# A change to a kernel

A Trainium2 kernel in Tile for eight cores. Each change is traced through the code before it is run; then its result is given, and at the end why.

## The inputs

From the reference program:

~~~python
D_MODEL = 1024
BATCH = 1
SEQ = 256
DEPTH = 2
POOL_WINDOWS = (2, 4, 8, 16)
POOL_GROUP_DIM = D_MODEL // 8
POOL_WIDTH = POOL_GROUP_DIM * len(POOL_WINDOWS)
ATTN_HEADS = 8
ATTN_HEAD_DIM = 64
ATTN_WIDTH = ATTN_HEADS * ATTN_HEAD_DIM
DILATED_BRANCHES = ((128, 1), (512, 4), (2048, 16))
ATTN_BLOCK = 128
EVEN_IN_WIDTH = POOL_WIDTH + 3 * ATTN_WIDTH
MIX_WIDTH = POOL_WIDTH + ATTN_WIDTH
SSM_EXPAND = 2
SSM_INNER = SSM_EXPAND * D_MODEL
SSM_HEAD_DIM = 64
SSM_HEADS = SSM_INNER // SSM_HEAD_DIM
SSM_GROUPS = 8
SSM_STATE = 128
SSM_CONV = 4
SSM_CHUNK = 128
SSM_CONV_DIM = SSM_INNER + 2 * SSM_GROUPS * SSM_STATE
SSM_IN_WIDTH = SSM_INNER + SSM_CONV_DIM + SSM_HEADS
PEER_HEADS = 8
PEER_N_KEYS = 128
PEER_N_EXPERTS = PEER_N_KEYS * PEER_N_KEYS
PEER_KEY_DIM = 256
PEER_HALF = PEER_KEY_DIM // 2
PEER_TOPK = 16
PEER_TOKEN_BLOCK = 128
PEER_V_SCALE = PEER_HEADS ** -0.5
N_EVEN = (DEPTH + 1) // 2
N_ODD = DEPTH // 2
EPS = 1e-6
~~~

The reference program's inputs, by name, type and shape, before any split over the cores:

~~~text
x: bfloat16 [1, 256, 1024]
attn_norm: bfloat16 [2, 1024]
ffn_norm: bfloat16 [2, 1024]
even_w_in: bfloat16 [1, 1024, 2048]
pool_w: bfloat16 [1, 4, 128, 128]
pool_scale: bfloat16 [1, 512]
q_gain: bfloat16 [1, 64]
k_gain: bfloat16 [1, 64]
even_w_out: bfloat16 [1, 1024, 1024]
ssm_w_in: bfloat16 [1, 1024, 6176]
conv_w: bfloat16 [1, 4, 4096]
conv_b: bfloat16 [1, 4096]
dt_bias: bfloat16 [1, 32]
a_log: bfloat16 [1, 32]
d_skip: bfloat16 [1, 32]
gate_gain: bfloat16 [1, 2048]
ssm_w_out: bfloat16 [1, 2048, 1024]
peer_w_q: bfloat16 [2, 1024, 2048]
peer_sub_keys: bfloat16 [2, 2, 128, 128]
peer_u: bfloat16 [2, 16384, 1024]
peer_v: bfloat16 [2, 16384, 1024]
~~~

## The kernel

This version passes the check below. Parts that the changes do not touch are left out, as marked.

~~~python
import numpy as np
import ml_dtypes
from concourse import mybir
import concourse.bass as bass
AX = ("core_a", "core_b", "hbm")
BF = mybir.dt.bfloat16
FH = mybir.dt.float16
F32 = mybir.dt.float32
I32 = mybir.dt.int32
OP = mybir.AluOpType
ACT = mybir.ActivationFunctionType
ALL = [list(range(8))]
EPS = 1e-6
ENGS = {mybir.EngineType.PE, mybir.EngineType.Activation, mybir.EngineType.DVE, mybir.EngineType.Pool, mybir.EngineType.SP}
DBG = None
def input_shard_spec():
    return {
        "pool_w": (None, ("core_a", "core_b"), "hbm", None),
        "pool_scale": (None, ("core_a", "core_b")),
        "dt_bias": (None, AX),
        "a_log": (None, AX),
        "d_skip": (None, AX),
# ... lines 23 to 28 left out
def _tables():
    q = np.arange(128)[:, None]
    k = np.arange(128)[None, :]
    bias = np.zeros((8, 128, 384), np.float32)
    for h in range(8):
        slope = 2.0 ** (-(h + 1))
        for b, (q0, k0) in enumerate(((0, 0), (128, 0), (128, 128))):
# ... lines 36 to 38 left out
            cnt += (d >= 0) & (d % 16 == 0)
            bias[h, :, b * 128:(b + 1) * 128] = np.where(cnt > 0, -slope * d + np.log(np.maximum(cnt, 1)), -1e30)
    pm = np.zeros((8, 128, 384), np.float16)
    for c in range(8):
# ... lines 43 to 61 left out
    ctab = np.concatenate([
        np.ascontiguousarray(cbf.astype(ml_dtypes.bfloat16)).reshape(128, -1).view(np.uint16),
        c16.reshape(128, -1).view(np.uint16),
        np.ascontiguousarray(ioi).view(np.uint16)], axis=1)
    htab = np.concatenate([bias.view(np.uint16), pm.view(np.uint16)], axis=2)
    return np.ascontiguousarray(ctab), np.ascontiguousarray(htab)
def kernel(tc, ins, outs):
    nc = tc.nc
    V, A, P, T, SP = nc.vector, nc.scalar, nc.gpsimd, nc.tensor, nc.sync
# ... lines 71 to 75 left out
    with ExitStack() as es:
# ... lines 77 to 80 left out
        def acc(shape=(128, 512), dt=F32):
            return psA.tile(list(shape), dt, name="acc", tag="acc")
        def mmt(shape=(128, 512), dt=F32):
            return psB.tile(list(shape), dt, name="mmt", tag="mmt")
# ... lines 85 to 88 left out
        rA = [pr.tile([128, 1024], FH, name=f"rA{i}") for i in range(4)]
        rH = [[pr.tile([128, 8, 128], FH, name=f"rH{i}{a}") for a in range(2)] for i in range(3)]
        rO = [pr.tile([128, 1024], BF, name=f"rO{i}") for i in range(2)]
        rI = [pr.tile([128, 48], FH, name=f"rI{i}") for i in range(4)]
        rG = [pr.tile([128, 8, 256], FH, name=f"rG{i}") for i in range(2)]
        shared = rA + rH[0] + rH[1] + rH[2] + rO + rI + rG
        cc = es.enter_context(tc.collective(replica_groups=ALL, shared_outs=[t[:] for t in shared], sems=40))
        semi = iter(cc.sems)
        trig = {}
        SYNC = mybir.DependencyInfo(mybir.DependencyClass.Sync, mybir.DependencyReason.DATA)
        def xfer(name, dst, src, **kw):
            s = next(semi)
            inc = cc.remote_dma_broadcast_einops(dst, src, remote_sem=s, **kw)
            trig[name] = cc.last_trigger
            cc.wait_inc(s, inc, acquire=[dst])
        def gate(dma, name):
            if name:
                t = trig[name] if isinstance(name, str) else name
                tc.add_manual_dep(dma.ins, getattr(t, "ins", t).name, SYNC, reason="dma turn")
        es.enter_context(tc.manual_schedule(engines=ENGS))
        def phase(name):
            cm = tc.sbuf_pool(name=name, bufs=1, reuse_waits="tile")
            return cm, cm.__enter__()
        m0cm, m0 = phase("m0")
        g3 = pw.tile([128, 3, 8], BF, name="g3")
        gA0 = m0.tile([128, 8], BF, name="gA0")
        ct = pw.tile([128, 384 + 768 + 256], mybir.dt.uint16, name="ct")
        idt = pw.tile([128, 128], mybir.dt.uint16, name="idt")
        xt = [m0.tile([128, 1024], BF, name=f"xt{a}") for a in range(2)]
# ... lines 118 to 120 left out
        A.dma_start(out=gA0[:], in_=ins["attn_norm"][0].rearrange("(p k) -> p k", k=8))
        A.preload_act_table_set("natural_log_exp_and_others")
        w0 = m0.tile([128, 8, 4, 64], BF, name="w0")
        w0src = ins["even_w_in"][0].rearrange("(p k) (s e) -> p (k s) e", k=8, s=4)
# ... lines 125 to 127 left out
        vrB = pw.tile([32, 128], BF, name="vrB")
# ... lines 129 to 142 left out
        ht = m0.tile([128, 1152], mybir.dt.uint16, name="ht")
# ... lines 144 to 146 left out
        pwt = m0.tile([64, 128], BF, name="pwt")
        SP.dma_start(out=pwt[:], in_=ins["pool_w"][0, 0])
        wo_g = m0.tile([128, 1024], BF, name="wo_g")
        SP.dma_start(out=wo_g[:], in_=ins["even_w_out"][0, bass.ds((pid // 2) * 128, 128), :])
        wo_h = m0.tile([128, 1024], BF, name="wo_h")
        SP.dma_start(out=wo_h[64:128, :], in_=ins["even_w_out"][0, bass.ds(pid * 64 + 512, 64), :])
        xo = m0.tile([32, 1024], BF, name="xo")
# ... lines 154 to 158 left out
        UT = {}
        VV = {}
        lands = {}
        def load_u(layer, j0, n, g, land=None, dve=True):
            t = None
            if land is not None:
                t = lands.get((layer, land))
                if t is None:
                    t = lands[layer, land] = puv.tile([128, 4, 1024], BF, name=f"v{land}", tag=f"v{land}")
            off = (j0 - 6) % 4 if layer == 0 else j0 % 4
            for i in range(0, n, 2):
                if land is None:
                    t = pu.tile([128, 2, 1024], BF, name="un", tag="un")
                o = off + i if land is not None else 0
                gi = g[i // 2] if isinstance(g, list) else g
                if dve:
                    src = ins["peer_u"][layer, (j0 + i) * 128:(j0 + i + 2) * 128].rearrange("(e p) (b c) -> b p e c", p=32, b=4)
                    for b in range(4):
                        gate(SP.dma_start(out=t[32 * b:32 * b + 32, o:o + 2].rearrange("p j (e c) -> p (j e) c", e=4), in_=src[b]), gi)
                else:
                    src = ins["peer_u"][layer].rearrange("(j p) d -> p j d", p=128)
                    gate(SP.dma_start(out=t[:, o:o + 2], in_=src[:, j0 + i:j0 + i + 2]), gi)
                for q in range(2):
                    u_tiles[layer, j0 + i + q] = (t, o + q)
        def load_v(layer, q, g):
            src = ins["peer_v"][layer].rearrange("(j p) d -> p j d", p=128)
            v_ = puv.tile([128, 4, 1024], BF, name=f"v{q}", tag=f"v{q}")
            gate(SP.dma_start(out=v_[:], in_=src[:, 4 * q:4 * q + 4]), g)
            VV[layer, q] = v_
        pend = []
        def fill_pe(layer, n):
            for _ in range(n):
# ... lines 191 to 194 left out
                if j % 4 == 0:
                    UT[layer, j // 4] = puv.tile([128, 4, 8, 128], BF, name=f"ut{j // 4}", tag=f"ut{j // 4}")
                pt = psT.tile([128, 8, 128], BF, name="pt", tag="pt")
# ... lines 198 to 203 left out
        def fill_dve(layer, n):
            for _ in range(n):
                j = u_next[layer]
                u_next[layer] += 1
                if j % 4 == 0:
                    UT[layer, j // 4] = puv.tile([128, 4, 8, 128], BF, name=f"ut{j // 4}", tag=f"ut{j // 4}")
                un, uj = u_tiles[layer, j]
                src = un[:, uj].bitcast(F32).rearrange("p (e i q) -> p q e i", e=4, q=4)
                V.transpose(UT[layer, j // 4][:, j % 4].rearrange("p k e -> p (k e)").bitcast(F32).rearrange("p (q e i) -> p q e i", q=4, e=4), src)
        def ut(layer, j, k):
            t = UT[layer, j // 4][:, j % 4]
            if (layer, j) in u_pe:
                return t[:, k]
            return t.rearrange("p k e -> p (k e)").rearrange("p (q e h) -> p q h e", q=4, h=2)[:, k // 2, k % 2]
        def fill_ev(eng):
            for e in eng:
                if not pend:
                    return
                dst, pt = pend.pop(0)
                if e == "A":
                    A.copy(dst, pt[:])
                else:
                    V.tensor_copy(dst, pt[:])
        def fill(layer, n, eng="AV"):
            for i in range(n):
                fill_pe(layer, 1)
                fill_ev(eng[i % len(eng)])
        wqs = [pw.tile([128, 8, 256], BF, name="wq0", tag="wq")]
        kr = pw.tile([128, 4, 128], BF, name="kr")
        SP.dma_start(out=wqs[0][:], in_=ins["peer_w_q"][0].rearrange("(p k) e -> p k e", k=8))
        SP.dma_start(out=kr[:], in_=ins["peer_sub_keys"].rearrange("l i k e -> k (l i) e"))
        load_u(0, 0, 6, "", dve=False)
        vr2 = pw.tile([32, 128], BF, name="vr2")
        V.memset(vr2[:], 0.0)
        wx = pw.tile([128, 8, 512], BF, name="wx")
        wz = pw.tile([128, 8, 260], BF, name="wz")
        wso = pw.tile([128, 2, 1024], BF, name="wso")
        hp = pw.tile([128, 3, 4], BF, name="hp")
        wsrc = ins["ssm_w_in"][0].rearrange("(p k) e -> p k e", k=8)
        def load_ssm_small():
            for i, nm in enumerate(("dt_bias", "a_log", "d_skip")):
                SP.dma_start(out=hp[:, i], in_=ins[nm][:, :].to_broadcast([128, 4]))
            for s in range(4):
                off = pid * 256 + s * 128 if s < 2 else pid * 128 + (2048 if s == 2 else 3072)
                SP.dma_start(out=vr2[4 * s:4 * s + 4, :], in_=ins["conv_w"][0, :, bass.ds(off, 128)])
                SP.dma_start(out=vr2[16 + s:17 + s, :], in_=ins["conv_b"][:, bass.ds(off, 128)])
            SP.dma_start(out=vr2[20:22, :], in_=ins["gate_gain"].rearrange("o (k p) -> (o k) p", p=128))
        def load_ssm_in(i, g):
            if i == 0:
                gate(SP.dma_start(out=wz[:, :, 256:260], in_=wsrc[:, :, bass.ds(pid * 4 + 6144, 4)]), g)
                gate(SP.dma_start(out=wx[:, :, 256:384], in_=wsrc[:, :, bass.ds(pid * 128 + 4096, 128)]), g)
            elif i == 1:
                gate(SP.dma_start(out=wx[:, :, 384:512], in_=wsrc[:, :, bass.ds(pid * 128 + 5120, 128)]), g)
            elif i == 2:
                gate(SP.dma_start(out=wx[:, :, 0:256], in_=wsrc[:, :, bass.ds(pid * 256 + 2048, 256)]), g)
            else:
                gate(SP.dma_start(out=wz[:, :, 0:256], in_=wsrc[:, :, bass.ds(pid * 256, 256)]), g)
        def load_wso(g):
            gate(SP.dma_start(out=wso[:], in_=ins["ssm_w_out"][0].rearrange("(c p) d -> p c d", p=128)), g)
        def load_wq1(g):
            wqs.append(pw.tile([128, 8, 256], BF, name="wq1", tag="wq"))
            gate(SP.dma_start(out=wqs[1][:], in_=ins["peer_w_q"][1].rearrange("(p k) e -> p k e", k=8)), g)
        wz0 = m0.tile([128, 512], BF, name="wz0")
        V.memset(wz0[:], 0.0)
        def warm(n, late=False):
            wps = acc()
            for _ in range(n):
                T.matmul(wps[:], ones16 if late else wz0[:, 0:128], c16[:, 0:4].rearrange("p c f -> p (c f)") if late else wz0[:], start=True, stop=True)
        warm(7)
        epsc = pw.tile([128, 1], F32, name="epsc")
        V.memset(epsc[:], EPS)
        ssq = m0.tile([128, 2], F32, name="ssq")
        junk = m0.tile([128, 1024], BF, name="junk")
        xg = m0.tile([128, 2, 8, 128], FH, name="xg")
        rx = m0.tile([128, 2], F32, name="rx")
        kk = m0.tile([128, 2, 64], F32, name="kk")
        lnx = m0.tile([128, 2], F32, name="lnx")
        gAf = m0.tile([128, 8], F32, name="gAf")
# ... lines 282 to 284 left out
        for a in range(2):
            xv_ = xt[a][:].rearrange("p (f k) -> p k f", k=8)
            for q in range(2):
                pt = (mmt if a == 0 else acc)((128, 4, 128), BF)
                for k in range(4):
                    T.transpose(pt[:, k], xv_[:, q * 4 + k], identb)
                if a == 1 and q == 1:
                    for k in range(4):
                        A.activation(xg[:, a, 4 + k], pt[:, k], ACT.Copy, scale=gAf[:, 4 + k:5 + k])
                else:
                    V.tensor_tensor(xg[:, a, q * 4:q * 4 + 4], pt[:], gAf[:, q * 4:q * 4 + 4].unsqueeze(2).to_broadcast([128, 4, 128]), op=OP.mult)
        A.activation(lnx[:], ssq[:], ACT.Ln, scale=1.0 / 1024, bias=epsc[:])
        A.activation(rx[:], lnx[:], ACT.Exp, scale=-0.5)
        av = m0.tile([128, 2, 2, 64], FH, name="av")
        qkn = m0.tile([128, 2, 2, 64], FH, name="qkn")
        sq2 = m0.tile([128, 4], F32, name="sq2")
        lq = m0.tile([128, 4], F32, name="lq")
        rq = m0.tile([128, 4], F32, name="rq")
        rqx = m0.tile([128, 4], F32, name="rqx")
        junk2 = m0.tile([128, 64], BF, name="junk2")
        junk3 = m0.tile([128, 64], BF, name="junk3")
        vt = pw.tile([128, 32], F32, name="vt")
        gq = pw.tile([64, 1], F32, name="gq")
# ... lines 308 to 320 left out
        pwT = m0.tile([128, 64], FH, name="pwT")
        wcat = m0.tile([128, 1024], FH, name="wcat")
        P.tensor_copy(wcat[64:128, :], wo_h[64:128, :])
        qT = m0.tile([64, 256], FH, name="qT")
        kT = m0.tile([64, 256], FH, name="kT")
        for a in range(2):
            A.activation(junk2[:], prj[a][:, 1], ACT.Square, scale=rx[:, a:a + 1], accum_out=sq2[:, a * 2:a * 2 + 1])
            V.tensor_scalar_mul(kk[:, a], prj[a][:, 2], rx[:, a:a + 1])
            V.scalar_tensor_tensor(junk3[:], kk[:, a], 1.0, kk[:, a], op0=OP.mult, op1=OP.mult,
                                   accum_out=sq2[:, a * 2 + 1:a * 2 + 2])
        A.activation(lq[:], sq2[:], ACT.Ln, scale=1.0 / 64, bias=epsc[:])
        A.activation(rq[:], lq[:], ACT.Exp, scale=-0.5)
        V.tensor_copy(vt[:], vtb_ps[:])
# ... lines 334 to 338 left out
        warm(2)
        T.matmul(wps2[0][:], pwT[:], wo_g[:, 0:512], start=True, stop=True)
        A.copy(wcat[0:64, 0:512], wps2[0][:])
        for a in range(2):
            V.tensor_tensor(qkn[:, a], prj[a][:, 1:3], rqx[:, 2 * a:2 * a + 2].unsqueeze(2).to_broadcast([128, 2, 64]), op=OP.mult)
            for i in range(2):
                T.transpose(pqk[:, i, a * 128:(a + 1) * 128], qkn[:, a, i], ident)
        T.matmul(wps2[1][:], pwT[:], wo_g[:, 512:1024], start=True, stop=True)
        V.tensor_scalar_mul(qT[:], pqk[:, 0], gq[:, 0:1])
        A.copy(kT[:], pqk[:, 1])
# ... lines 349 to 351 left out
        sc = [acc((128, 128)), acc((128, 256))]
        T.matmul(sc[0][:], qT[:, 0:128], kT[:, 0:128], start=True, stop=True)
        T.matmul(sc[1][:], qT[:, 128:256], kT[:], start=True, stop=True)
        catp = acc((128, 256))
        T.matmul(catp[0:64, :], av[:, 0, 0], pm[:, 0:256], start=True, stop=False)
        T.matmul(catp[0:64, 128:256], av[:, 1, 0], pm[:, 256:384], start=False, stop=True)
        warm(2)
        sb = [m0.tile([128, 128], F32, name="sb0"), m0.tile([128, 256], F32, name="sb1")]
        mx = m0.tile([128, 2], F32, name="mx")
        nmx = m0.tile([128, 2], F32, name="nmx")
        pr_t = [m0.tile([128, 128], FH, name="pr0"), m0.tile([128, 256], FH, name="pr1")]
        lsum = m0.tile([128, 2], F32, name="lsum")
        rl = m0.tile([128, 2], F32, name="rl")
        dg = m0.tile([128, 2, 128], FH, name="dg")
        pTp = [acc((128, 128)), acc((128, 256))]
        pT = [m0.tile([128, 128], FH, name="pT0"), m0.tile([128, 256], FH, name="pT1")]
        catT = [m0.tile([128, 128], FH, name=f"catT{a}") for a in range(2)]
        def soft_max(a):
            V.tensor_reduce(mx[:, a:a + 1], sb[a][:], axis=mybir.AxisListType.X, op=OP.max)
            V.tensor_scalar_mul(nmx[:, a:a + 1], mx[:, a:a + 1], -1.0)
            A.activation(pr_t[a][:], sb[a][:], ACT.Exp, bias=nmx[:, a:a + 1], accum_out=lsum[:, a:a + 1])
        def soft_norm(a):
            V.reciprocal(rl[:, a:a + 1], lsum[:, a:a + 1])
            V.tensor_scalar_mul(dg[:, a], ident, rl[:, a:a + 1])
            for b in range(a + 1):
                T.matmul(pTp[a][:, b * 128:(b + 1) * 128], pr_t[a][:, b * 128:(b + 1) * 128], dg[:, a], start=True, stop=True)
            A.copy(pT[a][:], pTp[a][:])
        def soft_out(a):
            for b in range(a + 1):
                T.matmul(catp[64:128, a * 128:(a + 1) * 128], av[:, b, 1], pT[a][:, b * 128:(b + 1) * 128], start=(b == 0), stop=(b == a))
            V.tensor_copy(catT[a][:], catp[:, a * 128:(a + 1) * 128])
        kTs = pw.tile([128, 4, 128], BF, name="kTs")
        V.tensor_tensor(sb[0][:], sc[0][:], bias_t[:, 0:128], op=OP.add)
        V.tensor_reduce(mx[:, 0:1], sb[0][:], axis=mybir.AxisListType.X, op=OP.max)
        V.tensor_scalar_mul(nmx[:, 0:1], mx[:, 0:1], -1.0)
        A.activation(pr_t[0][:], sb[0][:], ACT.Exp, bias=nmx[:, 0:1], accum_out=lsum[:, 0:1])
        A.copy(wcat[0:64, 512:1024], wps2[1][:])
        V.tensor_tensor(sb[1][:], sc[1][:], bias_t[:, 128:384], op=OP.add)
# ... lines 390 to 396 left out
        V.tensor_scalar_mul(dg[:, 0], ident, rl[:, 0:1])
        A.activation(pr_t[1][:], sb[1][:], ACT.Exp, bias=nmx[:, 1:2], accum_out=lsum[:, 1:2])
        T.matmul(pTp[0][:], pr_t[0][:], dg[:, 0], start=True, stop=True)
        A.copy(pT[0][:], pTp[0][:])
        warm(1)
        V.reciprocal(rl[:, 1:2], lsum[:, 1:2])
        V.tensor_scalar_mul(dg[:, 1], ident, rl[:, 1:2])
        def cat(a):
            for b in range(a + 1):
                T.matmul(catp[64:128, a * 128:(a + 1) * 128], av[:, b, 1], pT[a][:, b * 128:(b + 1) * 128], start=(b == 0), stop=(b == a))
        cat(0)
        V.tensor_copy(catT[0][:], catp[:, 0:128])
        for b in range(2):
            T.matmul(pTp[1][:, b * 128:(b + 1) * 128], pr_t[1][:, b * 128:(b + 1) * 128], dg[:, 1], start=True, stop=True)
        A.copy(pT[1][:], pTp[1][:])
        A.copy(kTs[:], kps[:])
        def send_half(name, ps2, rcv):
            sn = pn.tile([128, 1024], FH, name="sn", tag="sn")
            V.tensor_copy(sn[:, 0:512], ps2[0][:])
            A.copy(sn[:, 512:1024], ps2[1][:])
            xfer(name, rcv[:], sn[:], rearrange="R (S i) f -> S (R i) f")
        gn = pw.tile([128, 3, 8], F32, name="gn")
        h = [pw.tile([128, 8, 16], F32, name=f"h{a}") for a in range(2)]
        fill_pe(0, 1)
        for a in range(2):
            ps2 = [acc(), acc()]
            for hf in range(2):
                mm_half = T.matmul(ps2[hf][:], catT[a][:], wcat[:, hf * 512:(hf + 1) * 512], start=True, stop=True)
            if a == 0:
                cat(1)
# ... lines 427 to 430 left out
                fill_pe(0, 1)
            send_half(f"mix0{a}", ps2, rA[a])
            if a == 0:
                V.tensor_copy(catT[1][:], catp[:, 128:256])
        load_u(0, 6, 2, mm_half, land=0, dve=False)
        V.tensor_copy(gn[:], g3[:])
        for a in range(2):
# ... lines 438 to 441 left out
        def reduce_half(a, rcv):
            ps = mmt((128, 8, 16))
            rv = rcv[:].rearrange("t (p k) -> t k p", k=8)
            for k in range(8):
                T.matmul(ps[:, k], rv[:, k], sel, start=True, stop=True)
            V.tensor_tensor(h[a][:], ps[:], h[a][:], op=OP.add)
        def rsqrt_g(*jobs):
            w = [[pn.tile([128, n], dt, name=f"{nm}{n}") for nm, dt in (("nv", F32), ("nyi", I32), ("ntt", F32))] for _, _, n, _ in jobs]
            for (v, yi, tt), (dst, ssum, n, scale) in zip(w, jobs):
                V.tensor_scalar(v[:], ssum, scale, EPS, op0=OP.mult, op1=OP.add)
            yield
            for v, yi, tt in w:
                V.tensor_scalar(yi[:], v[:].bitcast(I32), -0.5, float(0x5F3759DF), op0=OP.mult, op1=OP.add)
            yield
            for it in range(2):
                for v, yi, tt in w:
                    V.tensor_tensor(tt[:], yi[:].bitcast(F32), yi[:].bitcast(F32), op=OP.mult)
                yield
                for v, yi, tt in w:
                    V.scalar_tensor_tensor(tt[:], tt[:], -0.5, v[:], op0=OP.mult, op1=OP.mult)
                yield
                for (v, yi, tt), (dst, ssum, n, scale) in zip(w, jobs):
                    V.scalar_tensor_tensor(dst if it == 1 else yi[:].bitcast(F32), tt[:], 1.5, yi[:].bitcast(F32), op0=OP.add, op1=OP.mult)
                yield
        def rsqrt_dve(*jobs):
            list(rsqrt_g(*jobs))
        def rn_a(a, rcv, goff):
            reduce_half(a, rcv)
            sq = pn.tile([128, 8, 16], BF, name="sq")
            A.activation(sq[:], h[a][:], ACT.Square)
            g = gn[:, goff]
            hg = pn.tile([128, 8, 16], F32, name="hg")
            V.tensor_tensor(hg[:], h[a][:], g.unsqueeze(2).to_broadcast([128, 8, 16]), op=OP.mult)
            return sq, hg
        def rn_ss(st):
            sq, hg = st
            ps = mmt((128, 16))
            for k in range(8):
                T.matmul(ps[:], onesb, sq[:, k], start=(k == 0), stop=(k == 7))
            rr = pn.tile([128, 16], F32, name="rr")
            return rr, ps
        def rn_gather(name, hg, rr, dst):
            hn = pn.tile([128, 8, 16], FH, name="hn")
            trig["e" + name] = V.tensor_tensor(hn[:], hg[:], rr[:].unsqueeze(1).to_broadcast([128, 8, 16]), op=OP.mult)
            xfer(name, dst[:], hn[:].rearrange("p k t -> p (k t)"), repeat="R p f -> S p R f")
        def rn_b(name, st, dst, newton=False):
            rr, ps = rn_ss(st)
            if newton:
                rsqrt_dve((rr[:], ps[:], 16, 1.0 / 1024))
            else:
                lr = pn.tile([128, 16], F32, name="lr")
                A.activation(lr[:], ps[:], ACT.Ln, scale=1.0 / 1024, bias=epsc[:])
                A.activation(rr[:], lr[:], ACT.Exp, scale=-0.5)
            rn_gather(name, st[1], rr, dst)
        def evr(t):
            return t[:].rearrange("p r (k i) -> p k r i", k=8)
        act = {}
        def front_q(layer, a, eng="V"):
            ev = evr(rH[0 if layer == 0 else 2][a])
            qTs = pk_.tile([128, 2, 128], FH, name=f"qTs{a}", tag=f"qTs{a}")
            ps = mmt((128, 2, 8, 16))
            for hf in range(2):
                for k in range(8):
                    T.matmul(ps[:, hf], wqs[layer][:, k, hf * 128:(hf + 1) * 128], ev[:, k], start=(k == 0), stop=(k == 7))
            A.copy(qTs[:, 0], ps[:, 0].rearrange("p r i -> p (r i)"))
            (A.copy if eng == "A" else V.tensor_copy)(qTs[:, 1], ps[:, 1].rearrange("p r i -> p (r i)"))
            return qTs
        def front_s(layer, qTs):
            s_ps = acc((128, 2, 128))
            for hf in range(2):
                T.matmul(s_ps[:, hf], qTs[:, hf], kTs[:, layer * 2 + hf], start=True, stop=True)
            return s_ps
        def pt_tile(shape, dt, name):
            return pk_.tile(shape, dt, name=name, tag=name)
# ... lines 516 to 599 left out
        def run(g, upto=None, n=None):
            for x in g:
                if x and x == upto:
                    return
                if n is not None:
                    n -= 1
                    if n <= 0:
                        return
        def send_idx(layer, a, sidx):
            ip = mmt((16, 3, 128), FH)
            for q in range(3):
                T.transpose(ip[:, q], topk_out[sidx][:, q], ident)
            si = pt_tile([16, 8, 3, 16], FH, f"si{a}")
            V.tensor_copy(si[:].rearrange("k s q i -> k q s i"), ip[:].rearrange("k q (s i) -> k q s i", s=8))
            xfer(f"idx{layer}{a}", rI[layer * 2 + a][:], si[:].rearrange("k s q i -> k s (q i)"), rearrange="R k S f -> S (R k) f")
        def act_group(layer, a, g):
            list(act_gen(layer, a, g))
        def act_gen(layer, a, g):
            if a not in act:
                act[a] = pk_.tile([128, 16, 128], FH, name=f"act{a}", tag=f"act{a}")
            ev = evr(rH[0 if layer == 0 else 2][a])
            ps = acc((128, 4, 128))
            for jj in range(4):
                if jj == 2:
                    yield
                for k in range(8):
                    T.matmul(ps[:, jj].rearrange("p (r i) -> p r i", r=8), ut(layer, 4 * g + jj, k),
                             ev[:, k], start=(k == 0), stop=(k == 7))
            A.activation(act[a][:, 4 * g:4 * g + 4], ps[:], ACT.Gelu)
            yield
        def onehots_g(layer, a, out):
            idx = rI[layer * 2 + a][:].rearrange("p (q g u) -> p q g u", q=3, u=2)
            oh1 = pk_.tile([128, 8, 128, 2], FH, name="oh1", tag="oh1")
            oh2 = pk_.tile([128, 8, 128, 2], FH, name="oh2", tag="oh2")
            gs = pk_.tile([128, 8, 16, 16], FH, name=f"gs{a}", tag=f"gs{a}")
            out += [oh1, oh2, gs]
            for gh in range(2):
                sl = slice(4 * gh, 4 * gh + 4)
                iob = io2.unsqueeze(1).to_broadcast([128, 4, 128, 2])
                def bc(q):
                    return idx[:, q, sl].unsqueeze(2).to_broadcast([128, 4, 128, 2])
                V.tensor_tensor(oh2[:, sl], iob, bc(1), op=OP.is_equal)
                yield
                V.tensor_tensor(oh1[:, sl], iob, bc(0), op=OP.is_equal)
                yield
                V.tensor_tensor(oh1[:, sl], oh1[:, sl], bc(2), op=OP.mult)
                yield "half"
        def onehots(layer, a):
            out = []
            list(onehots_g(layer, a, out))
            return out
        def gate_mm(ohs, q, eng):
            oh1, oh2, gs = ohs
            ps = mmt((128, 4, 128))
            for t in range(4):
                tt = q * 4 + t
                T.matmul(ps[:, t], oh2[:, tt // 2, :, tt % 2], oh1[:, tt // 2, :, tt % 2], start=True, stop=True)
            dst = gs[:, :, :, q * 4:q * 4 + 4].rearrange("p s j t -> p (s j) t")
            if eng == "A":
                A.copy(dst, ps[:].rearrange("p t e -> p e t"))
            else:
                V.tensor_copy(dst, ps[:].rearrange("p t e -> p e t"))
        def send_gates(layer, a, ohs):
            xfer(f"gate{layer}{a}", rG[a][:], ohs[2][:].rearrange("p s j t -> p s (j t)"), rearrange="R p S f -> S p R f")
        def apply_gates(a):
            gv = rG[a][:].rearrange("p r (j t) -> p j r t", j=16)
            for j0, n in ((12, 4), (0, 4), (4, 8)):
                av_ = act[a][:, j0:j0 + n].rearrange("p j (r t) -> p j r t", r=8)
                V.tensor_tensor(av_, av_, gv[:, j0:j0 + n], op=OP.mult)
        VORD = [12, 13, 14, 15, 0, 1, 2, 3, 4, 5, 6, 7, 8, 9, 10, 11]
        def experts(layer, a, hf, js, st):
            if hf not in st:
                st[hf] = acc()
            for j in [VORD[i] for i in js]:
                T.matmul(st[hf][:], act[a][:, j], VV[layer, j // 4][:, j % 4, hf * 512:(hf + 1) * 512],
                         start=(j == VORD[0]), stop=(j == VORD[15]))
        def send_experts(layer, a, hf, st):
            sn = pn.tile([128, 512], FH, name="snv", tag="snv")
            trig[f"e{layer}{a}{hf}"] = V.tensor_copy(sn[:, 0:256], st[hf][:, 0:256])
            A.copy(sn[:, 256:512], st[hf][:, 256:512])
            xfer(f"ffn{layer}{a}{hf}", rA[2 + a][:, hf * 512:(hf + 1) * 512], sn[:], rearrange="R (S i) f -> S (R i) f")
        r0 = rn_a(0, rA[0], 0)
        fill_ev("V")
        warm(2, True)
        fill_pe(0, 1)
        rr0, ps0 = rn_ss(r0)
        lr = pn.tile([128, 16], F32, name="lr")
        A.activation(lr[:], ps0[:], ACT.Ln, scale=1.0 / 1024, bias=epsc[:])
        A.activation(rr0[:], lr[:], ACT.Exp, scale=-0.5)
        r1 = rn_a(1, rA[1], 0)
        rn_gather("ag00", r0[1], rr0, rH[0][0])
        fill_pe(0, 1)
        fill_ev("V")
        warm(1, True)
        rn_b("ag01", r1, rH[0][1])
        warm(2, True)
        fill_pe(0, 1)
        fill_ev("VV")
        warm(1, True)
        load_u(0, 8, 2, "ag01", dve=False)
        load_u(0, 10, 4, "ag01")
        load_u(0, 14, 2, "ag01", land=2)
        load_v(0, 3, "ag01")
        A.preload_act_table_set("gelu_and_others")
        fill(0, 1, "V")
        q0 = front_q(0, 0, "A")
# ... lines 706 to 711 left out
        ag = act_gen(0, 0, 0)
        next(ag)
        s1 = front_s(0, q1)
        g1 = topk_g(s1, "b")
        run(g0, "cand")
        fill(0, 1, "A")
        next(ag)
        run(g1, n=4)
        run(g0)
# ... lines 721 to 725 left out
        act_group(0, 1, 0)
        fill_dve(0, 2)
        o0 = []
        og = onehots_g(0, 0, o0)
        for _ in range(6):
# ... lines 731 to 733 left out
        act_group(0, 1, 1)
        load_v(0, 0, "idx00")
        load_v(0, 1, "idx00")
        act_group(0, 0, 2)
        gate_mm(o0, 0, "A")
        gate_mm(o0, 1, "A")
        ag = act_gen(0, 1, 2)
        next(ag)
        send_idx(0, 1, "b")
        gate_mm(o0, 2, "A")
        gate_mm(o0, 3, "A")
        send_gates(0, 0, o0)
        next(ag)
        fill_dve(0, 4)
        o1 = []
        og = onehots_g(0, 1, o1)
        run(og, "half")
        load_v(0, 2, "gate00")
        load_ssm_small()
        load_u(1, 0, 4, "gate00")
        act_group(0, 0, 3)
        act_group(0, 1, 3)
        A.preload_act_table_set("exp_and_others")
        apply_gates(0)
        run(og)
        st = {}
        experts(0, 0, 0, range(2), st)
        gate_mm(o1, 0, "A")
        gate_mm(o1, 1, "A")
        experts(0, 0, 0, range(2, 6), st)
        gate_mm(o1, 2, "A")
        gate_mm(o1, 3, "A")
        send_gates(0, 1, o1)
        load_ssm_in(0, "gate01")
        experts(0, 0, 0, range(6, 16), st)
        apply_gates(1)
        send_experts(0, 0, 0, st)
        fill_dve(1, 4)
        load_ssm_in(1, "e000")
        experts(0, 0, 1, range(16), st)
        send_experts(0, 0, 1, st)
        load_ssm_in(2, "e001")
        load_u(1, 4, 2, "e001")
        vt2_ps = mmt((128, 32), BF)
        T.transpose(vt2_ps[:], vr2[:], identb[0:32, 0:32])
        vt2 = pw.tile([128, 32], F32, name="vt2")
        V.tensor_copy(vt2[:], vt2_ps[:])
        hpf = pw.tile([128, 3, 4], F32, name="hpf")
        V.tensor_copy(hpf[:], hp[:])
        dcol = pw.tile([128, 2], F32, name="dcol")
        for hh in range(4):
            V.tensor_scalar_mul(dcol[(hh % 2) * 64:(hh % 2) * 64 + 64, hh // 2:hh // 2 + 1], hpf[(hh % 2) * 64:(hh % 2) * 64 + 64, 2, hh:hh + 1], 0.5)
        an = pw.tile([128, 4], F32, name="an")
        A.activation(an[:], hpf[:, 1], ACT.Exp)
        id4 = pw.tile([4, 4], F32, name="id4")
        V.tensor_copy(id4[:], identb[0:4, 0:4])
        m1cm, m1 = phase("m1")
        cdiag = m1.tile([128, 20, 128], BF, name="cdiag")
        def make_cdiag(lo, hi):
            for i in range(lo, hi):
                P.tensor_scalar(cdiag[:, i], identb, vt2[:, i:i + 1], 1.0, op0=OP.mult, op1=OP.mult)
        make_cdiag(0, 10)
        xp = m1.tile([128, 4, 260], FH, name="xp")
        V.memset(xp[:, :, 0:3], 0.0)
        xc = m1.tile([128, 4, 256], FH, name="xc")
        st = {}
        experts(0, 1, 0, range(16), st)
        send_experts(0, 1, 0, st)
        make_cdiag(10, 20)
        r0 = rn_a(0, rA[2], 2)
        experts(0, 1, 1, range(4), st)
        rn_b("ag10", r0, rH[1][0], newton=True)
        load_ssm_in(3, "eag10")
        experts(0, 1, 1, range(4, 16), st)
        send_experts(0, 1, 1, st)
        fill_dve(1, 2)
        load_u(1, 6, 2, "e011")
        S = [{}, {}]
        def flat(ps):
            return ps[:].rearrange("p c r i -> p c (r i)")
        def silu2(name, src):
            e = m1.tile([128, 2, 128], F32, name=name, tag=name[:2])
            A.activation(e[:], src, ACT.Tanh, scale=0.5)
            return e
        def aux(shape, dt=F32):
            return psT.tile(list(shape), dt, name="pt", tag="pt")
        def conv(a, c0):
            cv = aux((128, 2, 128))
            o = a * 128
            for c in range(c0, c0 + 2):
                for j in range(4):
                    T.matmul(cv[:, c - c0], cdiag[:, c * 4 + j], xp[:, c, j + o:j + o + 128], start=(j == 0), stop=False)
                T.matmul(cv[:, c - c0], cdiag[:, 16 + c], ones16, start=False, stop=True)
            return cv
        def proj(a, w, c0):
            ev = evr(rH[1][a])
            ps = acc((128, 2, 8, 16))
            for c in range(2):
                for k in range(8):
                    T.matmul(ps[:, c], w[:, k, (c0 + c) * 128:(c0 + c + 1) * 128], ev[:, k], start=(k == 0), stop=(k == 7))
            return ps
        def ssm_bc(a):
            ev = evr(rH[1][a])
            o = a * 128
            s_ = S[a]
            dps = mmt((4, 8, 16))
            for k in range(8):
                T.matmul(dps[:], wz[:, k, 256:260], ev[:, k], start=(k == 0), stop=(k == 7))
            bc_ps = proj(a, wx, 2)
            dts = m1.tile([4, 128], F32, name=f"dts{a}")
            V.tensor_copy(dts[:], dps[:].rearrange("p r i -> p (r i)"))
            V.tensor_copy(xp[:, 2:4, 3 + o:131 + o], flat(bc_ps))
            dtp = mmt((128, 4))
            T.transpose(dtp[:], dts[:], id4[:])
            dtr = m1.tile([128, 4], F32, name=f"dtr{a}")
            V.tensor_tensor(dtr[:], dtp[:], hpf[:, 0], op=OP.add)
            ab = m1.tile([128, 4], F32, name=f"ab{a}")
            V.scalar_tensor_tensor(ab[:], dtr[:], -1.0, dtr[:], op0=OP.mult, op1=OP.max)
            A.activation(ab[:], ab[:], ACT.Exp, scale=-1.0)
            s_.update(dtr=dtr, ab=ab)
        def ssm_ln(a):
            u = S[a]["ab"]
            y = m1.tile([128, 4], F32, name=f"ly{a}")
            e = m1.tile([128, 4], F32, name=f"le{a}")
            S[a]["ab"] = y
            V.tensor_scalar(e[:], u[:], -0.30685, 1.0, op0=OP.mult, op1=OP.add)
            V.tensor_tensor(y[:], e[:], u[:], op=OP.mult)
            for _ in range(2):
                A.activation(e[:], y[:], ACT.Exp, scale=-1.0)
                yield
                V.scalar_tensor_tensor(e[:], u[:], 1.0, e[:], op0=OP.add, op1=OP.mult)
                V.scalar_tensor_tensor(y[:], e[:], -1.0, y[:], op0=OP.add, op1=OP.add)
            yield
        def ssm_dt(a):
            s_ = S[a]
            dt_t = m1.tile([128, 4], F32, name=f"dt_t{a}")
            V.scalar_tensor_tensor(dt_t[:], s_["dtr"][:], 0.0, s_["ab"][:], op0=OP.max, op1=OP.add)
            ndA = m1.tile([128, 4], FH, name=f"ndA{a}")
            V.tensor_tensor(ndA[:], dt_t[:], an[:], op=OP.mult)
            dA = m1.tile([128, 4], FH, name=f"dA{a}")
            V.tensor_scalar_mul(dA[:], ndA[:], -1.0)
            s_.update(dt=dt_t, dA=dA, ndA=ndA)
        def ssm_x(a):
            o = a * 128
            x_ps = proj(a, wx, 0)
            V.tensor_copy(xp[:, 0:2, 3 + o:131 + o], flat(x_ps))
        def ssm_z(a):
            S[a]["z"] = proj(a, wz, 0)
        def ssm_conv(a, c0):
            o = a * 128
            cv = conv(a, c0)
            sg = silu2(f"e{'x' if c0 == 0 else 'b'}{a}", cv[:])
            V.scalar_tensor_tensor(xc[:, c0:c0 + 2, o:o + 128], sg[:], 1.0, cv[:], op0=OP.add, op1=OP.mult)
        def ssm_dec(a):
            s_ = S[a]
            dec = m1.tile([128, 4, a + 1, 128], FH, name=f"dec{a}")
            for s in range(a, -1, -1):
                d_ps = acc((128, 4, 128))
                for hh in range(4):
                    b1 = s_["dA"][:, hh:hh + 1].to_broadcast([128, 128])
                    if s < a:
                        b0 = S[0]["dA"][:, hh:hh + 1].to_broadcast([128, 128])
                        T.matmul(d_ps[:, hh], b0, ones16, start=(hh == 0), stop=False)
                    T.matmul(d_ps[:, hh], b1, tri, start=(s == a and hh == 0), stop=False)
                T.matmul(d_ps[:], tri, S[s]["ndA"][:].unsqueeze(2).to_broadcast([128, 4, 128]), start=False, stop=(s < a))
                if s == a:
                    T.matmul(d_ps[:], identb, maskneg.unsqueeze(1).to_broadcast([128, 4, 128]), start=False, stop=True)
                A.activation(dec[:, :, s], d_ps[:], ACT.Exp)
            s_["dec"] = dec
        def ssm_zg(a):
            s_ = S[a]
            s_["zt"] = silu2(f"ez{a}", flat(s_["z"]))
        def ssm_zm(a):
            s_ = S[a]
            zg = s_["zg"] = s_["zt"]
            V.scalar_tensor_tensor(zg[:], zg[:], 1.0, flat(s_["z"]), op0=OP.add, op1=OP.mult)
        def ssm_mid(a):
            s_ = S[a]
            o = a * 128
            cb_ps = mmt((128, a + 1, 128))
            for s in range(a + 1):
                T.matmul(cb_ps[:, s], xc[:, 2, s * 128:(s + 1) * 128], xc[:, 3, o:o + 128], start=True, stop=True)
            xT_ps = mmt((128, 4, 64), FH)
            for c in range(2):
                T.transpose(xT_ps[:, 2 * c:2 * c + 2].rearrange("p h e -> p (h e)"), xc[:, c, o:o + 128], ident)
            dec = s_["dec"]
            cb = m1.tile([128, (a + 1) * 128], FH, name=f"cb{a}")
            V.tensor_scalar_mul(cb[:], cb_ps[:].rearrange("p s l -> p (s l)"), 0.25)
            xdt = m1.tile([128, 4, 64], FH, name=f"xdt{a}")
            V.scalar_tensor_tensor(xdt[:], xT_ps[:], 0.5, s_["dt"][:].unsqueeze(2).to_broadcast([128, 4, 64]), op0=OP.mult, op1=OP.mult)
            s_["xdt"] = xdt
            df = dec[:].rearrange("p h s l -> p h (s l)")
            V.tensor_tensor(df, df, cb[:].unsqueeze(1).to_broadcast([128, 4, (a + 1) * 128]), op=OP.mult)
        def ssm_y(a):
            s_ = S[a]
            y_ps = acc((128, 2, 128))
            for hh in range(4):
                yh = y_ps[(hh % 2) * 64:(hh % 2) * 64 + 64, hh // 2]
                for s in range(a + 1):
                    T.matmul(yh, S[s]["xdt"][:, hh], s_["dec"][:, hh, s], start=(s == 0), stop=(s == a))
            s_["y"] = y_ps
        def ssm_gate(a):
            s_ = S[a]
            o = a * 128
            y_ps = s_["y"]
            y1 = m1.tile([128, 2, 128], F32, name=f"y1{a}")
            ysq = m1.tile([128, 2, 128], BF, name=f"ysq{a}")
            for c in range(2):
                V.scalar_tensor_tensor(y1[:, c], xc[:, c, o:o + 128], dcol[:, c:c + 1], y_ps[:, c], op0=OP.mult, op1=OP.add)
            V.scalar_tensor_tensor(y1[:], y1[:], 0.5, s_["zg"][:], op0=OP.mult, op1=OP.mult)
            s_.update(y1=y1, ysq=ysq)
        def ssm_sq(a):
            s_ = S[a]
            A.activation(s_["ysq"][:], s_["y1"][:], ACT.Square)
        def ssm_yt(a):
            s_ = S[a]
            yT = s_["yT"] = m1.tile([128, 2, 128], FH, name=f"yT{a}")
            for c in range(2):
                V.tensor_scalar_mul(yT[:, c], s_["y1"][:, c], vt2[:, 20 + c:21 + c])
        def ssm_ss(a):
            s_ = S[a]
            ss_ps = mmt((128, 1))
            for c in range(2):
                T.matmul(ss_ps[:], s_["ysq"][:, c], onesb[:, 0:1], start=(c == 0), stop=(c == 1))
            ry = s_["ry"] = m1.tile([128, 1], F32, name=f"ry{a}")
            return ry[:], ss_ps[:], 1, 1.0 / 256
        def ssm_out(a):
            s_ = S[a]
            yT, ry = s_["yT"], s_["ry"]
            ps2 = [acc(), acc()]
            for hf in range(2):
                for c in range(2):
                    T.matmul(ps2[hf][:], yT[:, c], wso[:, c, hf * 512:(hf + 1) * 512], start=(c == 0), stop=(c == 1))
            s_["o"] = ps2
        def ssm_send(a):
            ry, ps2 = S[a]["ry"], S[a]["o"]
            sn = pn.tile([128, 1024], FH, name="sn", tag="sn")
            V.tensor_scalar_mul(sn[:, 0:512], ps2[0][:], ry[:])
            A.activation(sn[:, 512:1024], ps2[1][:], ACT.Copy, scale=ry[:])
            xfer(f"mix1{a}", rA[a][:], sn[:], rearrange="R (S i) f -> S (R i) f")
        ssm_bc(0)
        r1 = rn_a(1, rA[3], 2)
        ssm_x(0)
        ln0 = ssm_ln(0)
        next(ln0)
        ssm_conv(0, 2)
        rr1, rps = rn_ss(r1)
        nw = rsqrt_g((rr1[:], rps[:], 16, 1.0 / 1024))
        for _ in range(4):
            next(nw)
        next(ln0)
        ssm_z(0)
        for _ in nw:
            pass
        rn_gather("ag11", r1[1], rr1, rH[1][1])
        next(ln0)
        ssm_dt(0)
        load_wso("eag11")
        load_u(1, 8, 2, "eag11")
        load_wq1("eag11")
        ssm_conv(0, 0)
        ssm_dec(0)
        ssm_zg(0)
        ssm_mid(0)
        fill_dve(1, 2)
        load_u(1, 10, 2, "ag11")
        load_u(1, 12, 4, "ag11", land=3)
        ssm_zm(0)
        ssm_bc(1)
        ln1 = ssm_ln(1)
        next(ln1)
        ssm_y(0)
        ssm_gate(0)
        ssm_x(1)
        next(ln1)
        ssm_sq(0)
        ssm_yt(0)
        ssm_conv(1, 2)
        next(ln1)
        ssm_dt(1)
        nw = rsqrt_g(ssm_ss(0))
        for _ in range(4):
            next(nw)
        ssm_z(1)
        ssm_out(0)
        ssm_conv(1, 0)
        for _ in nw:
            pass
        ssm_send(0)
        ssm_dec(1)
        ssm_zg(1)
        ssm_mid(1)
        A.preload_act_table_set("gelu_and_others")
        ssm_y(1)
        ssm_zm(1)
        ssm_gate(1)
        fill_dve(1, 1)
        ssm_sq(1)
        r0 = rn_a(0, rA[0], 1)
        ssm_yt(1)
        rr0, rps = rn_ss(r0)
        rsqrt_dve((rr0[:], rps[:], 16, 1.0 / 1024), ssm_ss(1))
        rn_gather("ag20", r0[1], rr0, rH[2][0])
        load_v(1, 0, "ag20")
        fill_dve(1, 1)
        ssm_out(1)
        ssm_send(1)
        fill_dve(1, 4)
        m1cm.__exit__(None, None, None)
        act.clear()
        load_v(1, 1, "mix11")
        q0 = front_q(1, 0, "A")
        r1 = rn_a(1, rA[1], 1)
        s0 = front_s(1, q0)
        g0 = topk_g(s0, "a")
        run(g0, n=3)
        ag = act_gen(1, 0, 0)
        next(ag)
        rr1, rps = rn_ss(r1)
        next(ag)
        for _ in rsqrt_g((rr1[:], rps[:], 16, 1.0 / 1024)):
            run(g0, n=1)
        rn_gather("ag21", r1[1], rr1, rH[2][1])
        load_v(1, 2, "ag21")
        run(g0, "cand")
        act_group(1, 0, 1)
        fill_dve(1, 1)
        run(g0)
        act_group(1, 0, 2)
        q1 = front_q(1, 1, "A")
        fill_dve(1, 1)
        ag = act_gen(1, 0, 3)
        next(ag)
        send_idx(1, 0, "a")
        load_v(1, 3, "idx10")
        s1 = front_s(1, q1)
        next(ag)
        g1 = topk_g(s1, "b")
        run(g1, n=4)
        act_group(1, 1, 0)
        act_group(1, 1, 1)
        o0 = []
        og = onehots_g(1, 0, o0)
        run(og, n=2)
        for _ in range(4):
# ... lines 1079 to 1087 left out
        ag = act_gen(1, 1, 3)
        next(ag)
        send_idx(1, 1, "b")
        next(ag)
        apply_gates(0)
        o1 = onehots(1, 1)
# ... lines 1094 to 1105 left out
        def final_begin(a):
            hi = pn.tile([128, 8, 16], BF, name="hhi")
            V.tensor_copy(hi[:], h[a][:])
            lo = pn.tile([128, 8, 16], BF, name="hlo")
            V.tensor_tensor(lo[:], h[a][:], hi[:], op=OP.subtract)
            return hi, lo
        def final_sum(a, hf, hl):
            ps = acc((16, 512))
            pv = ps[:].rearrange("t (p k) -> t k p", k=8)
            for k in range(8):
                T.matmul(pv[:, k], hl[0][:, k], identb[:, 64 * hf:64 * hf + 64], start=(k == 0), stop=False)
                T.matmul(pv[:, k], hl[1][:, k], identb[:, 64 * hf:64 * hf + 64], start=False, stop=False)
            T.matmul(ps[:], sel, rA[2 + a][:, hf * 512:(hf + 1) * 512], start=False, stop=True)
            return ps
        def final_send(a, ps2):
            ob = pn.tile([16, 1024], BF, name="ob")
            V.tensor_copy(ob[:, 0:512], ps2[0][:])
            A.copy(ob[:, 512:1024], ps2[1][:])
            xfer(f"out{a}", rO[a][:], ob[:], repeat="R p f -> S (R p) f")
            SP.dma_start(out=out[0, a * 128:(a + 1) * 128], in_=rO[a][:])
# ... lines 1126 to 1134 left out
~~~

## The check

Each version is built for the chip and then run in the instruction-level simulator with its race detector on. The run must end, and the outputs must be finite and agree with the reference within bounds. A version can fail by a data race, a semaphore race, a deadlock, NaN or inf, wrong values, a read of memory that it has not written, or a refusal by the build. The simulator fills memory that was never written with NaN and refuses most reads of bytes that still belong to an earlier tile. Tile gives a tile its slot at its first write; tiles of one tag take their slots in the order in which the code first writes them, while other ready work may be reordered; a deadlock over slots is found when the kernel is built.

## Change 1, to the kernel above

~~~diff
--- before.py
+++ after.py
@@ -753,7 +753,7 @@
         load_u(1, 0, 4, "gate00")
         act_group(0, 0, 3)
         act_group(0, 1, 3)
-        A.preload_act_table_set("exp_and_others")
+        A.preload_act_table_set("natural_log_exp_and_others")
         apply_gates(0)
         run(og)
         st = {}
@@ -802,11 +802,11 @@
         make_cdiag(10, 20)
         r0 = rn_a(0, rA[2], 2)
         experts(0, 1, 1, range(4), st)
-        rn_b("ag10", r0, rH[1][0], newton=True)
+        rn_b("ag10", r0, rH[1][0])
         load_ssm_in(3, "eag10")
         experts(0, 1, 1, range(4, 16), st)
         send_experts(0, 1, 1, st)
-        fill_dve(1, 2)
+        load_wso("e011")
         load_u(1, 6, 2, "e011")
         S = [{}, {}]
         def flat(ps):
@@ -832,17 +832,16 @@
                 for k in range(8):
                     T.matmul(ps[:, c], w[:, k, (c0 + c) * 128:(c0 + c + 1) * 128], ev[:, k], start=(k == 0), stop=(k == 7))
             return ps
-        def ssm_bc(a):
+        def ssm_raw(a):
             ev = evr(rH[1][a])
-            o = a * 128
-            s_ = S[a]
             dps = mmt((4, 8, 16))
             for k in range(8):
                 T.matmul(dps[:], wz[:, k, 256:260], ev[:, k], start=(k == 0), stop=(k == 7))
-            bc_ps = proj(a, wx, 2)
             dts = m1.tile([4, 128], F32, name=f"dts{a}")
             V.tensor_copy(dts[:], dps[:].rearrange("p r i -> p (r i)"))
-            V.tensor_copy(xp[:, 2:4, 3 + o:131 + o], flat(bc_ps))
+            S[a]["dts"] = dts
+        def ssm_raw2(a):
+            dts = S[a]["dts"]
             dtp = mmt((128, 4))
             T.transpose(dtp[:], dts[:], id4[:])
             dtr = m1.tile([128, 4], F32, name=f"dtr{a}")
@@ -850,7 +849,14 @@
             ab = m1.tile([128, 4], F32, name=f"ab{a}")
             V.scalar_tensor_tensor(ab[:], dtr[:], -1.0, dtr[:], op0=OP.mult, op1=OP.max)
             A.activation(ab[:], ab[:], ACT.Exp, scale=-1.0)
-            s_.update(dtr=dtr, ab=ab)
+            if a == 0:
+                A.activation(ab[:], ab[:], ACT.Ln, bias=1.0)
+            S[a].update(dtr=dtr, ab=ab)
+        def ssm_bc(a):
+            S[a]["bc"] = proj(a, wx, 2)
+        def ssm_xp(a, c0, key):
+            o = a * 128
+            V.tensor_copy(xp[:, c0:c0 + 2, 3 + o:131 + o], flat(S[a][key]))
         def ssm_ln(a):
             u = S[a]["ab"]
             y = m1.tile([128, 4], F32, name=f"ly{a}")
@@ -874,15 +880,15 @@
             V.tensor_scalar_mul(dA[:], ndA[:], -1.0)
             s_.update(dt=dt_t, dA=dA, ndA=ndA)
         def ssm_x(a):
-            o = a * 128
-            x_ps = proj(a, wx, 0)
-            V.tensor_copy(xp[:, 0:2, 3 + o:131 + o], flat(x_ps))
+            S[a]["x"] = proj(a, wx, 0)
         def ssm_z(a):
             S[a]["z"] = proj(a, wz, 0)
         def ssm_conv(a, c0):
+            cv = conv(a, c0)
+            S[a][c0] = cv, silu2(f"e{'x' if c0 == 0 else 'b'}{a}", cv[:])
+        def ssm_cv(a, c0):
             o = a * 128
-            cv = conv(a, c0)
-            sg = silu2(f"e{'x' if c0 == 0 else 'b'}{a}", cv[:])
+            cv, sg = S[a][c0]
             V.scalar_tensor_tensor(xc[:, c0:c0 + 2, o:o + 128], sg[:], 1.0, cv[:], op0=OP.add, op1=OP.mult)
         def ssm_dec(a):
             s_ = S[a]
@@ -916,6 +922,10 @@
             xT_ps = mmt((128, 4, 64), FH)
             for c in range(2):
                 T.transpose(xT_ps[:, 2 * c:2 * c + 2].rearrange("p h e -> p (h e)"), xc[:, c, o:o + 128], ident)
+            s_.update(cb=cb_ps, xT=xT_ps)
+        def ssm_mid2(a):
+            s_ = S[a]
+            cb_ps, xT_ps = s_["cb"], s_["xT"]
             dec = s_["dec"]
             cb = m1.tile([128, (a + 1) * 128], FH, name=f"cb{a}")
             V.tensor_scalar_mul(cb[:], cb_ps[:].rearrange("p s l -> p (s l)"), 0.25)
@@ -971,71 +981,88 @@
             V.tensor_scalar_mul(sn[:, 0:512], ps2[0][:], ry[:])
             A.activation(sn[:, 512:1024], ps2[1][:], ACT.Copy, scale=ry[:])
             xfer(f"mix1{a}", rA[a][:], sn[:], rearrange="R (S i) f -> S (R i) f")
+        ssm_raw(0)
         ssm_bc(0)
+        ssm_raw2(0)
+        A.preload_act_table_set("exp_and_others")
+        ssm_dt(0)
+        ssm_xp(0, 2, "bc")
+        ssm_x(0)
+        ssm_xp(0, 0, "x")
         r1 = rn_a(1, rA[3], 2)
-        ssm_x(0)
-        ln0 = ssm_ln(0)
-        next(ln0)
         ssm_conv(0, 2)
+        ssm_conv(0, 0)
         rr1, rps = rn_ss(r1)
+        ssm_dec(0)
+        ssm_cv(0, 2)
         nw = rsqrt_g((rr1[:], rps[:], 16, 1.0 / 1024))
         for _ in range(4):
             next(nw)
-        next(ln0)
-        ssm_z(0)
+        ssm_cv(0, 0)
+        ssm_mid(0)
         for _ in nw:
             pass
         rn_gather("ag11", r1[1], rr1, rH[1][1])
-        next(ln0)
-        ssm_dt(0)
-        load_wso("eag11")
         load_u(1, 8, 2, "eag11")
         load_wq1("eag11")
-        ssm_conv(0, 0)
-        ssm_dec(0)
+        load_u(1, 12, 4, "ag11", land=3)
+        ssm_z(0)
         ssm_zg(0)
-        ssm_mid(0)
-        fill_dve(1, 2)
-        load_u(1, 10, 2, "ag11")
-        load_u(1, 12, 4, "ag11", land=3)
+        ssm_mid2(0)
+        fill_dve(1, 1)
+        ssm_y(0)
         ssm_zm(0)
-        ssm_bc(1)
-        ln1 = ssm_ln(1)
-        next(ln1)
-        ssm_y(0)
         ssm_gate(0)
-        ssm_x(1)
-        next(ln1)
         ssm_sq(0)
         ssm_yt(0)
-        ssm_conv(1, 2)
+        ssm_raw(1)
+        ssm_bc(1)
+        ssm_raw2(1)
+        ln1 = ssm_ln(1)
+        nw = rsqrt_g(ssm_ss(0))
+        next(nw)
+        next(nw)
         next(ln1)
-        ssm_dt(1)
-        nw = rsqrt_g(ssm_ss(0))
-        for _ in range(4):
-            next(nw)
-        ssm_z(1)
+        next(nw)
+        next(nw)
+        ssm_xp(1, 2, "bc")
         ssm_out(0)
-        ssm_conv(1, 0)
         for _ in nw:
             pass
         ssm_send(0)
+        ssm_x(1)
+        ssm_conv(1, 2)
+        next(ln1)
+        fill_dve(1, 1)
+        load_u(1, 10, 2, "mix10")
+        ssm_xp(1, 0, "x")
+        next(ln1)
+        ssm_cv(1, 2)
+        ssm_dt(1)
+        ssm_z(1)
+        ssm_conv(1, 0)
+        r0 = rn_a(0, rA[0], 1)
         ssm_dec(1)
+        ssm_cv(1, 0)
+        rr0, rps = rn_ss(r0)
         ssm_zg(1)
         ssm_mid(1)
+        nw = rsqrt_g((rr0[:], rps[:], 16, 1.0 / 1024))
+        for _ in range(4):
+            next(nw)
+        ssm_mid2(1)
+        for _ in nw:
+            pass
+        rn_gather("ag20", r0[1], rr0, rH[2][0])
         A.preload_act_table_set("gelu_and_others")
+        load_v(1, 0, "ag20")
         ssm_y(1)
         ssm_zm(1)
         ssm_gate(1)
-        fill_dve(1, 1)
         ssm_sq(1)
-        r0 = rn_a(0, rA[0], 1)
         ssm_yt(1)
-        rr0, rps = rn_ss(r0)
-        rsqrt_dve((rr0[:], rps[:], 16, 1.0 / 1024), ssm_ss(1))
-        rn_gather("ag20", r0[1], rr0, rH[2][0])
-        load_v(1, 0, "ag20")
-        fill_dve(1, 1)
+        fill_dve(1, 2)
+        rsqrt_dve(ssm_ss(1))
         ssm_out(1)
         ssm_send(1)
         fill_dve(1, 4)
~~~

### Trace

1. The diff, hunk by hunk.
- Hunk 1: the activation table preloaded after `act_group(0, 1, 3)` becomes `natural_log_exp_and_others`.
- Hunk 2: `rn_b("ag10", ...)` drops `newton=True`. `fill_dve(1, 2)` is removed, and `load_wso("e011")` is added before `load_u(1, 6, 2, "e011")`.
- Hunks 3 and 4: `ssm_bc` splits into `ssm_raw`, `ssm_raw2`, `ssm_bc` and `ssm_xp`. Half 0 gets a ScalarE `Ln` in place of `ssm_ln`. This touches `dts`, `dtp`, `ab` and `xp`.
- Hunk 5: `ssm_x` only stores the PSUM tile. `ssm_conv` keeps `cv` and `sg`, and `ssm_cv` does the product into `xc`.
- Hunk 6: `ssm_mid` stores `cb` and `xT`, and `ssm_mid2` consumes them.
- Hunk 7: the SSM sequence is reordered. The `load_u`, `fill_dve`, `load_v` and `rn_gather` calls move, touching tags `acc`, `mmt`, `pt`, `un`, `v3` and `ut{g}`.

2. Hunks 1 and 2, the tables. The non-newton branch of `rn_b` runs `Ln` then `Exp` on `ps`. The Trainium skill's ScalarE page states that `natural_log_exp_and_others` holds both. `lr` is written by the first activation before the second reads it, and `rr` by the second before `rn_gather`. `epsc` was set by `V.memset(epsc[:], EPS)`. This closes.

3. Hunk 2, gates. `load_wso("e011")` looks up `trig["e011"]`. `send_experts(0, 1, 1, st)` on the line above stores `trig[f"e{layer}{a}{hf}"]`, so the key exists. `wso` has one writer, because the old `load_wso("eag11")` is removed, and its first reader is `ssm_out(0)`. The load is traced before that, so Tile draws the dependency.

4. Hunk 4, half 0. After `A.activation(ab[:], ab[:], ACT.Exp, scale=-1.0)`, `ab` is exp(-|dtr|). Then `ACT.Ln, bias=1.0` gives ln(1 + exp(-|dtr|)). `ssm_dt(0)` computes max(dtr, 0) + ab, which is softplus. The old path reached the same `ab` by two Newton steps. For half 1 the `Ln` is skipped and `ssm_ln(1)` is advanced three times. The first `next` stops after the first Exp. The second does the first update and the second Exp. The third does the last update. `ssm_dt(1)` comes after the third. The value is complete.

5. Are all new dictionary keys filled before use?
- `S[0]["dts"]`: `ssm_raw(0)` precedes `ssm_raw2(0)`.
- `S[0]["bc"]`: `ssm_bc(0)` precedes `ssm_xp(0, 2, "bc")`.
- `S[0]["x"]`: `ssm_x(0)` precedes `ssm_xp(0, 0, "x")`.
- `S[a][2]` and `S[a][0]`: each `ssm_conv` precedes its `ssm_cv`.
- `cb` and `xT`: each `ssm_mid` precedes its `ssm_mid2`.
- Half 1 keeps the same order.

`ssm_conv(1, 2)` reads `xp[:, 2:4]` from column 128 on. Columns 128 to 130 come from half 0 and the rest from `ssm_xp(1, 2, "bc")`, which is earlier. `ssm_conv(1, 0)` follows `ssm_xp(1, 0, "x")`. No reader precedes its writer here.

6. PSUM slots. `conv(0, 2)` and `conv(0, 0)` are both live in tag `pt` until `ssm_cv`. With two slots they fit, but the `psT` count is in a part left out. In `mmt`, `rps` from `rn_ss(r0)`, `cb_ps` and `xT_ps` follow one another while the first read of `rps` stands after `ssm_mid(1)`. With two slots, the transposes into `xT_ps` would wait on the VectorE read of `rps`. That read needs the earlier `onesb` matmuls and, under `manual_schedule`, the VectorE instructions written before it, all of them ahead of the transposes, and no result of the transposes, so no ring shows here. In `acc`, `bc` is read by `ssm_xp` before the two tiles of `ssm_out(0)` arrive. `z` and `y` are freed by `ssm_zm` and `ssm_gate`. No cycle shows, though the pool sizes cannot be checked.

7. Tag `un`. Layer 1 pairs load as (0,1), (2,3), (4,5), (6,7), (8,9), and (10,11) comes later. At `load_u(1, 8, 2, "eag11")`, four blocks are transposed, so (4,5), (6,7) and (8,9) are live. That is three tiles, as many as `load_u(0, 0, 6, ...)` loads at the start. `load_u(1, 10, 2, "mix10")` stands after two single fills, j=4 and j=5, which release (4,5). `trig["mix10"]` was stored by `ssm_send(0)` above it. The slots appear to work out.

8. How many layer 1 transposes are there now? Each `fill_dve(1, n)` takes `j = u_next[layer]` and writes `UT[layer, j // 4][:, j % 4]`.

Before the change, the fills ahead of `act_gen(1, 0, 3)` are 4 (after `send_experts(0, 0, 0, st)`), 2 (after `send_experts(0, 1, 1, st)`), 2 (after `ssm_mid(0)`), 1 (after `ssm_gate(1)`), 1 (after `load_v(1, 0, ...)`), 4 (after `ssm_send(1)`), 1 and 1. The sum is 16, exactly j=0 to 15, which are the blocks `load_u(1, ...)` fetches: 4+2+2+2+2+4 = 16.

After the change they are 4, 1 (after `ssm_mid2(0)`), 1 (after `ssm_conv(1, 2)`), 2 (before `rsqrt_dve(ssm_ss(1))`), 4, 1 and 1. The sum is 14, so the last j is 13.

9. Could an unprinted line make up the two? The old code already consumed 16 entries. A further `fill_dve` would look up `u_tiles[1, 16]`, which no load creates, and the old code passed. So no unprinted layer 1 `fill_dve` exists, and `u_next[1]` starts at 0. The hunks change no line after `fill_dve(1, 4)`, so nothing later adds any.

10. Following the reader by hand.
- Group 0 reads j=0..3, written in the first fill.
- Group 1, after 12 fills, reads j=4..7.
- Group 2, after 13 fills, reads j=8..11.
- `act_gen(1, 0, 3)`, after 14 fills, first does jj=0 and 1, j=12 and 13, both written.

On its second `next`, jj=2 gives `ut(1, 14, k)`, which is `UT[1, 3][:, 2]`. The key exists, because j=12 created the tile, so Python raises nothing. But partitions 0..127 of `[:, 2]` and `[:, 3]` of this tile have no writer. If the slot of tag `ut3` was used before, it carried layer 0's `UT[0, 3]`; those bytes are not this tile's. `T.matmul(..., ut(layer, 4 * g + jj, k), ev[:, k], ...)` takes them as the stationary operand. `act_gen(1, 1, 3)` would read them again.

11. Is block 14 at least loaded? `load_u(1, 12, 4, "ag11", land=3)` fetches j=12..15 into the `v3` tile, but only rows for 12 and 13 are transposed. `load_v(1, 3, "idx10")` then reuses `v3`, so the untransposed data is lost. Nothing later repairs `UT[1, 3]`.

12. Weighing. The reordered SSM phase looks consistent in values, keys and gates, and the slot questions are only possible trouble. The missing fills are certain on every schedule: 14 transposes feed a reader of 16 blocks. The forecast is a read of unwritten or another tile's bytes in `UT[1, 3]` at `act_gen(1, 0, 3)`, met before any output comparison.

Verdict before the run: it reads memory that it has not written, or goes out of bounds (chance of passing: 3 in 100).

### Result

The version read memory that it had not written, or went out of bounds.

~~~text
concourse.bass_interp.WorkerFailure: Worker process crashed during simulation: 1 (exit code 1), 2 (exit code 1), 4 (exit code 1), 5 (exit code 1), 6 (exit code 1), 8 (exit code 1)
Worker 1 raised RuntimeError: Attempt to read data for sbuf tensor ut3_2017 (id: 277) accessed memory that's potentially conflicting with
- ut3_1032 (line 209, id: 157)
(The other workers' errors are in this exception's `raised`, and on stderr.)
~~~

## Trying a fix

Step 10 found this fault. The refused read of `ut3_2017` (id 277) is layer 1's `UT[1, 3]`; `ut3_1032` (id 157, line 209) is layer 0's tile from `fill_dve`. Two transposes must be supplied before the second half of `act_gen(1, 0, 3)`; the fill after `ssm_send(1)` follows every layer 1 load.

~~~diff
--- before.py
+++ after.py
@@ -1066,5 +1066,5 @@
         ssm_out(1)
         ssm_send(1)
-        fill_dve(1, 4)
+        fill_dve(1, 6)
         m1cm.__exit__(None, None, None)
         act.clear()
~~~

The counts become 4, 1, 1, 2, 6, 1 and 1, sixteen in all. The enlarged fill takes j=8 to 13, and the two single fills take 14 and 15 before their reader and before `v3` is reused. It adds no PSUM tile and needs only loads already traced. The remaining risk is a value error or race in the reordered SSM phase that the refused read hid; its printed dependencies hold. Chance of passing: 88 in 100.

The patched version passed the check.

The run confirms the patch, but not on a chip, where the patched version was not run. The patch cures the fault and gives up no part of the change. The `fill_dve(1, 2)` before `rsqrt_dve(ssm_ss(1))` could likely take the two blocks instead (untested). The try's "follows every layer 1 load" holds for `load_u` only: `load_v(1, 1, "mix11")` stands later.

## Why change 1 failed

The check's own rule decides the case: most reads of bytes that still belong to an earlier tile are refused, and this one was. Before the change, sixteen transposes stood ahead of the second half of `act_gen(1, 0, 3)`, so every block it read had a writer. That block 14 was the exact read refused is likely; the message gives no index.

By the code a chip would be harmed too (not run): layer 0's leftover weights would serve as the stationary operand for blocks 14 and 15, giving wrong activations.

The trace in hindsight. The forecast was right, by the real cause. Steps 8 to 10 decided it, and they hold. The slot doubts in steps 6 and 7 rested on left-out counts for `psT`, `mmt`, `acc` and `un`. The patched version keeps that order of tiles and passes, so they cause no deadlock there. Step 11's loss of the landed data rests on the unprinted slot count of `v3`. Step 9's claim about unprinted fills is an inference from the 16 loaded blocks, and the patched version's total of 16 agrees with it. The run showed no second fault.

To carry over. When a change moves or removes calls that advance a shared counter, such as `fill_dve`, add up the totals before and after and compare the running count with the highest block each reader takes. A tile created by its first block hides the missing later ones from Python.
